# A change to a kernel

A Trainium2 kernel in Tile. Each change is traced through the code before it is run; then its result is given, and at the end why.

## The inputs

From the reference program:

~~~python
D_MODEL = 1024
BATCH = 1
SEQ = 128
DEPTH = 2
DEC_BATCH = 1
DEC_SEQ = 512
PAST_LEN = 128
GRID_W = 64
N_MIXERS = 2
N_CONV_LAYERS = (DEPTH + 1) // 2
N_SSD_LAYERS = DEPTH // 2
CONV_WIDTH = 2 * D_MODEL
CONV_K = 31
SSD_INNER = 2 * D_MODEL
SSD_HEAD_DIM = 64
SSD_HEADS = SSD_INNER // SSD_HEAD_DIM
SSD_GROUPS = 4
D_STATE = 128
SSD_CONV_K = 5
CHUNK = 128
XBC_DIM = SSD_INNER + 2 * SSD_GROUPS * D_STATE
SSD_PROJ_DIM = SSD_INNER + XBC_DIM + 2 * SSD_HEADS
EPS = 1e-6
kernel_name = 'conv_ssd_hybrid_diffusion_step'
_drawn_inputs = setup_inputs
def setup_inputs(seed: int = 0) -> dict:
    key = jax.random.key(seed)
    ks = jax.random.split(key, 32)
    f32 = jnp.float32
    nc, ns = N_CONV_LAYERS, N_SSD_LAYERS
    def nrm(k, shape, s):
        return jax.random.normal(k, shape, f32) * s
    def dt_bias(k):
        dt = jnp.exp(jax.random.uniform(k, (ns, SSD_HEADS), f32, math.log(1e-3), math.log(1e-1)))
        return dt + jnp.log(-jnp.expm1(-dt))
    state_shape = (DEC_BATCH, ns, SSD_HEADS, SSD_HEAD_DIM, D_STATE)
    return {
        'x_prompt': nrm(ks[0], (BATCH, SEQ, D_MODEL), 1.0),
        'x_sample': nrm(ks[1], (DEC_BATCH, DEC_SEQ, D_MODEL), 1.0),
        'state_fwd': nrm(ks[2], state_shape, 0.5),
        'state_bwd': nrm(ks[3], state_shape, 0.5),
        'c': nrm(ks[4], (DEC_BATCH, D_MODEL), 1.0),
        'c_ctx': nrm(ks[5], (D_MODEL,), 1.0),
        'ada_w': nrm(ks[6], (DEPTH, D_MODEL, 3 * D_MODEL), 0.5 * D_MODEL ** -0.5),
        'ada_b': nrm(ks[7], (DEPTH, 3 * D_MODEL), 0.02),
        'norm_g': 1.0 + nrm(ks[8], (DEPTH, D_MODEL), 0.1),
        'conv_w_in': nrm(ks[9], (nc, D_MODEL, 3 * CONV_WIDTH), D_MODEL ** -0.5),
        'conv_b_in': nrm(ks[10], (nc, 3 * CONV_WIDTH), 0.02),
        'conv_w_dw': nrm(ks[11], (nc, CONV_K, CONV_WIDTH), CONV_K ** -0.5),
        'conv_b_dw': nrm(ks[12], (nc, CONV_WIDTH), 0.02),
        'conv_ln_g': 1.0 + nrm(ks[13], (nc, CONV_WIDTH), 0.1),
        'conv_ln_b': nrm(ks[14], (nc, CONV_WIDTH), 0.02),
        'conv_w_out': nrm(ks[15], (nc, CONV_WIDTH, D_MODEL), CONV_WIDTH ** -0.5),
        'ssd_w_in': nrm(ks[16], (ns, D_MODEL, SSD_PROJ_DIM), D_MODEL ** -0.5),
        'ssd_w_conv': nrm(ks[17], (ns, SSD_CONV_K, XBC_DIM), SSD_CONV_K ** -0.5),
        'ssd_b_conv': nrm(ks[18], (ns, XBC_DIM), 0.02),
        'ssd_dt_bias_f': dt_bias(ks[19]),
        'ssd_dt_bias_b': dt_bias(ks[20]),
        'ssd_a_log_f': jnp.log(jax.random.uniform(ks[21], (ns, SSD_HEADS), f32, 1.0, 16.0)),
        'ssd_a_log_b': jnp.log(jax.random.uniform(ks[22], (ns, SSD_HEADS), f32, 1.0, 16.0)),
        'ssd_d': 1.0 + nrm(ks[23], (ns, SSD_HEADS), 0.1),
        'ssd_norm_g': 1.0 + nrm(ks[24], (ns, SSD_INNER), 0.1),
        'ssd_w_out': nrm(ks[25], (ns, SSD_INNER, D_MODEL), SSD_INNER ** -0.5),
        'final_norm_g': 1.0 + nrm(ks[26], (D_MODEL,), 0.1),
    }
def setup_inputs(seed=0):
    import zlib
    import numpy as np
    out = dict(_drawn_inputs(seed))
    spreads = {}
    factors = {'conv_b_in': 8.0, 'conv_b_dw': 6.715, 'conv_ln_b': 8.0, 'ssd_d': 5.682}
    for name, (base, spread) in spreads.items():
        noise = np.random.default_rng([zlib.crc32(name.encode()), seed]).standard_normal(out[name].shape)
        drawn = base * np.exp(spread * noise) if base else spread * noise
        out[name] = jnp.asarray(drawn.astype(out[name].dtype))
    for name, factor in factors.items():
        out[name] = (out[name] * factor).astype(out[name].dtype)
    return out
~~~

## The kernel

This version passes the check below. Parts that the changes do not touch are left out, as marked.

~~~python
from contextlib import ExitStack
import concourse.bass as bass
import concourse.tile as tile
from concourse import mybir
from concourse._compat import with_exitstack
F32 = mybir.dt.float32
F32R = mybir.dt.float32r
I32 = mybir.dt.int32
AF = mybir.ActivationFunctionType
ALU = mybir.AluOpType
P = 128
NT = 640
NP = 128
HN = 320
KD = 8
EPS = 1e-6
CK = 31
NH = 32
NG = 4
PW = 642
_C = {}
_n = 0
# ... lines 23 to 29 left out
NCST = _n
@with_exitstack
def trunk(ctx: ExitStack, tc: tile.TileContext, a: dict):
    nc = tc.nc
    PSUM = bass.MemoryType.PSUM
    gp = ctx.enter_context(tc.tile_pool(name="gp", bufs=1))
    dr = ctx.enter_context(tc.tile_pool(name="dr", bufs=1, space=bass.MemoryType.DRAM))
    V, S, G, T = nc.vector, nc.scalar, nc.gpsimd, nc.tensor
    cst = gp.tile([P, NCST], F32, name="cst")
    nc.sync.dma_start(out=cst, in_=a["cst"])
    def c(name, i=0, n=1):
        o = _C[name][0] + i
        return cst[:, o : o + n]
    eye = c("eye", 0, 128)
    ones = gp.tile([P, P], F32, name="ones")
    V.memset(ones, 1.0)
    epsb = gp.tile([P, 1], F32, name="epsb")
    V.memset(epsb, EPS)
    x = []
    for k in range(KD):
        t = gp.tile([P, NT], F32, name=f"x{k}")
        nc.sync.dma_start(out=t, in_=a["x"][:, k, :])
        x.append(t)
    def split_w(src, n, sub, pool=gp, bufs=(2, 3, 3)):
        wf = pool.tile([P, 1024], F32, tag="wf", bufs=bufs[0], name="wf")
        nc.sync.dma_start(out=wf[:, :n], in_=src)
        wh = pool.tile([P, 1024], F32R, tag="wh", bufs=bufs[1], name="wh")
        S.copy(out=wh[:, :n], in_=wf[:, :n])
        wl = pool.tile([P, 1024], F32R, tag="wl", bufs=bufs[2], name="wl")
        sub.tensor_sub(out=wl[:, :n], in0=wf[:, :n], in1=wh[:, :n].bitcast(F32))
        return wh, wl
    sc32 = gp.tile([P, KD, 2], F32, name="sc32")
    S.activation(out=sc32, in_=c("cond", 0, 16).rearrange("p (k c) -> p k c", c=2), func=AF.Silu)
    scr = gp.tile([P, KD, 4], F32R, name="scr")
    S.copy(out=scr[:, :, 0:2], in_=sc32)
    V.tensor_sub(out=scr[:, :, 2:4], in0=sc32, in1=scr[:, :, 0:2].bitcast(F32))
    mod = [gp.tile([P, 24, 2], F32, name=f"mod{l}") for l in range(2)]
    def ada_block(l, q, ptile, sub, **kw):
        ps = ptile("ada_ps")
        for kh in range(2):
            wh, wl = split_w(a["w_ada"][l, q, kh], 1024, sub, **kw)
            for k4 in range(4):
                k = kh * 4 + k4
                T.matmul(ps[0:4, 0:256], lhsT=scr[:, k, :], rhs=wh[:, k4 * 256 : k4 * 256 + 256], start=k == 0, stop=False)
                T.matmul(ps[0:4, 0:256], lhsT=scr[:, k, :], rhs=wl[:, k4 * 256 : k4 * 256 + 256], start=False, stop=k == 7)
        row = gp.tile([4, 256], F32, tag="ada_row", bufs=1, name="ada_row")
        V.tensor_copy(out=row, in_=ps[0:4, 0:256])
        ps2 = ptile("ada_ps2")
        for j in range(2):
            T.matmul(ps2[:, 2 * j : 2 * j + 2], lhsT=row[:, j * 128 : j * 128 + 128], rhs=c("sel", 0, 2)[0:4, :], start=True, stop=True)
        for j in range(2):
            V.tensor_scalar(out=mod[l][:, 2 * q + j, :], in0=ps2[:, 2 * j : 2 * j + 2], scalar1=c("ada_b", 24 * l + 2 * q + j), scalar2=None, op0=ALU.add)
    gsc = [gp.tile([P, KD, 2], F32, name=f"gsc{l}") for l in range(2)]
    def ada_scale(l, k):
        V.tensor_scalar(out=gsc[l][:, k, :], in0=mod[l][:, 8 + k, :], scalar1=1.0, scalar2=c(f"ng{l}", k), op0=ALU.add, op1=ALU.mult)
    def dense(ps, wh, wl, wcol, hi, lo, k, first, last):
        ws, wls = wh[:, wcol : wcol + 128], wl[:, wcol : wcol + 128]
        for n, (w, h) in enumerate(((ws, hi), (ws, lo), (wls, hi))):
            for b in range(2):
                T.matmul(ps[b][:, 0:HN], lhsT=w, rhs=h[:, b * HN : b * HN + HN], start=first and n == 0, stop=last and n == 2)
    def dense_all(ps, wh, wl, tiles, wofs):
        nk = len(tiles)
        for b in range(2):
            for k, (hi, lo) in enumerate(tiles):
                ws, wls = wh[:, wofs[k] : wofs[k] + 128], wl[:, wofs[k] : wofs[k] + 128]
                for n, (w, t) in enumerate(((ws, hi), (ws, lo), (wls, hi))):
                    T.matmul(ps[b][:, 0:HN], lhsT=w, rhs=t[:, b * HN : b * HN + HN], start=k == 0 and n == 0, stop=k == nk - 1 and n == 2)
    SEGS = ((0, 0, 0, 128), (0, 128, 1, 192), (1, 0, 1, 320))
    def rms_rstd(tiles, ptile, ttile):
        acc = ttile("rms_acc")
        S.activation(out=acc, in_=tiles[0], func=AF.Square)
        for k in range(1, KD):
            sq = ttile("rms_sq")
            S.activation(out=sq, in_=tiles[k], func=AF.Square)
            V.tensor_add(out=acc, in0=acc, in1=sq)
        rs = ttile("rms_rs")
        for b in range(2):
            ps = ptile("rms_ps")
            T.matmul(ps[:, 0:HN], lhsT=ones, rhs=acc[:, b * HN : b * HN + HN], start=True, stop=True)
            S.activation(out=rs[:, b * HN : b * HN + HN], in_=ps[:, 0:HN], func=AF.Sqrt, scale=1.0 / 1024, bias=epsb)
            V.reciprocal(out=rs[:, b * HN : b * HN + HN], in_=rs[:, b * HN : b * HN + HN])
        return rs
    def hbuf(name, dt=F32R):
        return gp.tile([P, NT], dt, tag="hT", bufs=16, name=name)
    def modulate(l, k, rs, ttile):
        t = ttile("modt")
        V.tensor_mul(out=t, in0=x[k], in1=rs)
        V.tensor_scalar(out=t[:, 0:NP], in0=t[:, 0:NP], scalar1=gsc[l][:, k, 0:1], scalar2=mod[l][:, k, 0:1], op0=ALU.mult, op1=ALU.add)
        V.tensor_scalar(out=t[:, NP:NT], in0=t[:, NP:NT], scalar1=gsc[l][:, k, 1:2], scalar2=mod[l][:, k, 1:2], op0=ALU.mult, op1=ALU.add)
        hi, lo = hbuf("h_hi"), hbuf("h_lo")
        S.copy(out=hi, in_=t)
        V.tensor_sub(out=lo, in0=t, in1=hi.bitcast(F32))
        return hi, lo
    first = {}
    h = []
    pa_ctx = ExitStack()
    pp = pa_ctx.enter_context(tc.tile_pool(name="l0ps", bufs=1, space=PSUM))
    def pada(name):
        return pp.tile([P, 512], F32, tag="ada", bufs=2, name=name)
    def mm(name):
        return [pp.tile([P, 512], F32, tag="mm", bufs=4, name=f"{name}{b}") for b in range(2)]
    with tc.tile_pool(name="sp", bufs=1) as sp:
        def stt(name):
            return sp.tile([P, NT], F32, tag="st", bufs=6, name=name)
        rs0 = rms_rstd(x, pada, stt)
        first = [(g, mm(f"u{g}_")) for g in (16, 0)]
# ... lines 136 to 147 left out
    with tc.tile_pool(name="l0", bufs=1) as lp:
        def cs(name, dt=F32):
            return lp.tile([P, NT], dt, tag="cs", bufs=32, name=name)
        vp = []
        for i in range(4):
            t = lp.tile([P, 158], F32, name=f"vp{i}")
            G.memset(t, 0.0)
            vp.append(t)
        s1 = lp.tile([P, NT], F32, name="s1")
        s2 = lp.tile([P, NT], F32, name="s2")
        def in_tile(mt):
            ps = mm(f"u{mt}_")
            wh, wl = split_w(a["w_in1"][mt], 1024, G)
            dense_all(ps, wh, wl, h, [k * 128 for k in range(KD)])
            return ps
        cv = [None] * 16
        def gate(i, psg, psa):
            sg = lp.tile([P, NT], F32, tag="tm", bufs=2, name="sg")
            for b in range(2):
                S.activation(out=sg[:, b * HN : b * HN + HN], in_=psg[b][:, 0:HN], func=AF.Sigmoid, bias=c("b_in", 16 + i))
            v = lp.tile([P, 512], F32, tag="v", bufs=3, name="v")
            vq = vp[i % 4]
            ba = c("b_in", i)
            V.scalar_tensor_tensor(out=vq[:, 15:143], in0=psa[0][:, 0:128], scalar=ba, in1=sg[:, 0:128], op0=ALU.add, op1=ALU.mult)
            V.scalar_tensor_tensor(out=v[:, 0:192], in0=psa[0][:, 128:320], scalar=ba, in1=sg[:, 128:320], op0=ALU.add, op1=ALU.mult)
            V.scalar_tensor_tensor(out=v[:, 192:512], in0=psa[1][:, 0:320], scalar=ba, in1=sg[:, 320:640], op0=ALU.add, op1=ALU.mult)
            return v, vq
        def conv(i, v, vq):
            def w(tap):
                return c("w_dw", i * CK + tap)
            acc = pp.tile([P, 512], F32, tag="cva", bufs=2, name="cva")
            S.activation(out=acc, in_=v, func=AF.Identity, scale=w(15), bias=c("b_dw", i))
            a3 = acc.rearrange("p (r w) -> p r w", w=64)
            v3 = v.rearrange("p (r w) -> p r w", w=64)
            out = cs(f"cv{i}")
            for tap in range(CK):
                d = tap - 15
                if d == 0:
                    continue
                lo, hi = max(0, -d), min(64, 64 - d)
                V.scalar_tensor_tensor(out=a3[:, :, lo:hi], in0=v3[:, :, lo + d : hi + d], scalar=w(tap), in1=a3[:, :, lo:hi], op0=ALU.mult, op1=ALU.add)
            S.copy(out=out[:, NP:NT], in_=acc)
            NB = 5
            acp = None
            for r in range(0, 30, NB):
                pr = lp.tile([P, NB, 128], F32, tag="pr", bufs=3, name="pr")
                for j in range(NB):
                    S.activation(out=pr[:, j, :], in_=vq[:, r + j : r + j + 128], func=AF.Copy, scale=w(r + j))
                if acp is None:
                    acp = pr
                else:
                    G.tensor_add(out=acp, in0=acp, in1=pr)
            last = lp.tile([P, 128], F32, tag="prl", bufs=1, name="prl")
            S.activation(out=last, in_=vq[:, 30:158], func=AF.Identity, scale=w(30), bias=c("b_dw", i))
            G.tensor_add(out=acp[:, 0:2, :], in0=acp[:, 0:2, :], in1=acp[:, 2:4, :])
            G.tensor_add(out=last, in0=last, in1=acp[:, 4, :])
            G.tensor_add(out=acp[:, 0, :], in0=acp[:, 0, :], in1=acp[:, 1, :])
            G.tensor_add(out=out[:, 0:NP], in0=last, in1=acp[:, 0, :])
            if i == 0:
                G.tensor_copy(out=s1, in_=out)
                S.activation(out=s2, in_=out, func=AF.Square)
            else:
                G.tensor_add(out=s1, in0=s1, in1=out)
                sq = lp.tile([P, NT], F32, tag="tm", bufs=2, name="sq")
                S.activation(out=sq, in_=out, func=AF.Square)
                G.tensor_add(out=s2, in0=s2, in1=sq)
            cv[i] = out
        sz = [None] * 16
        for blk in range(4):
            for i in range(4 * blk, 4 * blk + 4):
                if i == 0:
                    psg, psa = first[0][1], first[1][1]
                else:
                    psg = in_tile(16 + i)
                    psa = in_tile(i)
                conv(i, *gate(i, psg, psa))
            for i in range(4 * blk, 4 * blk + 4):
                ps = in_tile(32 + i)
                sz[i] = cs(f"sz{i}")
                for b in range(2):
                    S.activation(out=sz[i][:, b * HN : b * HN + HN], in_=ps[b][:, 0:HN], func=AF.Silu, bias=c("b_in", 32 + i))
            ada_block(0, 8 + blk, pada, G)
        for q in range(8):
            ada_block(1, q, pada, V)
        for k in range(KD):
            ada_scale(1, k)
        mu = lp.tile([P, NT], F32, tag="tm", bufs=2, name="mu")
        rl = lp.tile([P, NT], F32, tag="tm", bufs=2, name="rl")
# ... lines 236 to 261 left out
        po1 = pa_ctx.enter_context(tc.tile_pool(name="o1ps", bufs=1, space=PSUM))
        def mm(name):
            return [po1.tile([P, 512], F32, tag="mm", bufs=6, name=f"{name}{b}") for b in range(2)]
        for pi, (m0, nm) in enumerate(((0, 3), (3, 3), (6, 2))):
            pss = [mm(f"o{m0 + j}_") for j in range(nm)]
            for kp in range(8):
                wh, wl = split_w(a[f"w_out1_{pi}"][kp], 2 * nm * 128, G)
# ... lines 269 to 272 left out
            for j in range(nm):
                m = m0 + j
                for b, col, cd, n in SEGS:
                    o = b * HN + col
                    V.scalar_tensor_tensor(out=x[m][:, o : o + n], in0=pss[j][b][:, col : col + n], scalar=mod[0][:, 16 + m, cd : cd + 1], in1=x[m][:, o : o + n], op0=ALU.mult, op1=ALU.add)
    pa_ctx.close()
    with tc.tile_pool(name="l1", bufs=1) as lp, tc.tile_pool(name="l1ps", bufs=1, space=PSUM) as pp:
        def pm(name):
            return pp.tile([P, 512], F32, tag="mm", bufs=3, name=name)
        def mm(name):
            return [pm(f"{name}{b}") for b in range(2)]
        def t2k(name):
            return lp.tile([P, 656], F32, tag="t2k", bufs=3, name=name)
        def tnt(name):
            return t2k(name)[:, 0:NT]
# ... lines 288 to 292 left out
        def in_tile(name, src):
            ps = mm(name)
            wh, wl = split_w(src, 1024, V)
            dense_all(ps, wh, wl, h, [k * 128 for k in range(KD)])
            return ps
        for q in range(8, 12):
            ada_block(1, q, pm, V)
        msk = lp.tile([P, P], I32, name="msk")
        nc.sync.dma_start(out=msk, in_=a["msk"])
        R = slice(0, 64)
        cols1 = [lp.tile([P, P], F32, name=f"cols1_{ch}") for ch in range(5)]
        cols2 = [lp.tile([P, P], F32, name=f"cols2_{ch}") for ch in range(5)]
        decb = lp.tile([P, 64, 5], F32, name="decb")
        acd = dr.tile([64, NT], F32, name="acd")
        decd = dr.tile([64, 5], F32, name="decd")
        if True:
            pdt = in_tile("dt", a["w_dt"])
            def tr(name):
                if name in ("xr", "rp", "e", "q"):
                    return lp.tile([P, NT], F32, tag="yhl", bufs=4, name=name)
                return lp.tile([P, NT], F32, tag="gf", bufs=5, name=name)
            xr, rp, e, q, t, u = (tr(n) for n in ("xr", "rp", "e", "q", "t", "u"))
            xr, rp, e, q, t, u = (z[R, :] for z in (xr, rp, e, q, t, u))
            for b in range(2):
                S.activation(out=xr[:, b * HN : b * HN + HN], in_=pdt[b][R, 0:HN], func=AF.Identity, bias=c("dtb")[R, :])
            V.tensor_scalar(out=rp, in0=xr, scalar1=0.0, scalar2=None, op0=ALU.max)
            V.scalar_tensor_tensor(out=e, in0=xr, scalar=-1.0, in1=xr, op0=ALU.mult, op1=ALU.min)
            S.activation(out=e, in_=e, func=AF.Exp)
            V.tensor_scalar(out=q, in0=e, scalar1=2.0, scalar2=None, op0=ALU.add)
# ... lines 322 to 336 left out
            an = lp.tile([P, 1], F32, name="an")
# ... lines 338 to 361 left out
            de = lp.tile([P, 5], F32, name="de")
# ... lines 363 to 366 left out
            for ch in range(5):
                for stk, cols in ((stk1, cols1), (stk2, cols2)):
                    pt = pp.tile([P, 512], F32, tag="tr", bufs=1, name="pt")
# ... lines 370 to 372 left out
        for i in range(2):
            t = lp.tile([P, 646], F32, name=f"up{i}")
# ... lines 375 to 379 left out
        def xbc(name, j, tag, bufs):
            ps = in_tile(name, a["w_xbc"][j])
            u = up[nup[0] % 2]
            nup[0] += 1
            S.copy(out=u[:, 2:130], in_=ps[0][:, 0:128])
            S.copy(out=u[:, 132:324], in_=ps[0][:, 128:320])
            S.copy(out=u[:, 324:644], in_=ps[1][:, 0:320])
            acc = t2k("cacc")[:, 0:PW]
            S.activation(out=acc, in_=u[:, 0:PW], func=AF.Identity, scale=c("w_c", j * 5), bias=c("b_c", j))
            for d in range(1, 5):
                V.scalar_tensor_tensor(out=acc, in0=u[:, d : d + PW], scalar=c("w_c", j * 5 + d), in1=acc, op0=ALU.mult, op1=ALU.add)
            o = lp.tile([P, PW], F32, tag=tag, bufs=bufs, name=name)
            S.activation(out=o, in_=acc, func=AF.Silu)
            return o
        def cofs(ch):
            return 0 if ch == 0 else 2 + ch * 128
        D8 = lambda ap: ap.rearrange("p (h q) -> p h q", h=8)
        def bc64(cols, o):
            return cols[:, o : o + 8].unsqueeze(2).broadcast_to([P, 8, 64])
        grp = {}
        def phase_a(g):
            xt = [lp.tile([P, 512], F32, tag="xt", bufs=10, name=f"xt{g}_{ch}") for ch in range(5)]
            for j in range(4):
                xs = xbc("xs", 4 * g + j, "xs", 1)
                pt = pp.tile([P, 512], F32, tag="tr", bufs=1, name="ptx")
# ... lines 405 to 408 left out
                pt = pp.tile([P, 512], F32, tag="tr", bufs=1, name="ptx4")
# ... lines 410 to 412 left out
            B = xbc("B", 16 + g, "bc", 2)
            Bt = lp.tile([P, 5, 128], F32, tag="Bt", bufs=1, name="Bt")
            for c0, c1 in ((0, 4), (4, 5)):
                pt = pp.tile([P, 512], F32, tag="tr", bufs=1, name="ptb")
# ... lines 417 to 420 left out
            C = xbc("C", 20 + g, "bc", 2)
            grp[g] = (xt, B, Bt, C, None)
            yield
        def phase_z(g):
            xt, B, Bt, C, _ = grp[g]
            zs = [lp.tile([P, 512], F32, tag="zs", bufs=5, name=f"zs{g}_{ch}") for ch in range(5)]
            for hf in range(2):
                ws = [split_w(a["w_z"][2 * g + hf, kh], 1024, V) for kh in range(2)]
                for ch in range(5):
                    ps = pm("pz")
                    for k in range(KD):
                        wh, wl = ws[k // 4]
                        o = (k % 4) * 256
                        for n, (st, mv) in enumerate(((h[k][0], wh), (h[k][0], wl), (h[k][1], wh))):
                            T.matmul(ps[:, 0:256], lhsT=st[:, ch * 128 : ch * 128 + 128], rhs=mv[:, o : o + 256], start=k == 0 and n == 0, stop=k == 7 and n == 2)
                    S.activation(out=zs[ch][:, hf * 256 : hf * 256 + 256], in_=ps[:, 0:256], func=AF.Silu)
                    if ch % 2:
                        yield
                yield
            grp[g] = (xt, B, Bt, C, zs)
        def phase_b(g):
# ... lines 442 to 444 left out
            for st, key, c0 in ((sf, "st_f", 1), (sb, "st_b", 4)):
                st[c0] = lp.tile([P, 512], F32, tag="st", bufs=7, name=f"{key}{c0}")
                nc.sync.dma_start(out=st[c0], in_=a[key][g])
            def chunk_state(ch, back):
                xw = lp.tile([P, 512], F32, tag="xw", bufs=2, name="xw")
                G.tensor_mul(out=D8(xw), in0=D8(xt[ch]), in1=bc64(cols2[ch], 32 * back + o8))
                ps = pp.tile([P, 512], F32, tag="b", bufs=4, name="pst")
                T.matmul(ps, lhsT=Bt[:, ch, :], rhs=xw, start=True, stop=True)
                return ps
            def chain(step, back):
                st = sb if back else sf
                ch = 4 - step if back else 1 + step
                nx = ch - 1 if back else ch + 1
                ps = chunk_state(ch, back)
                st[nx] = lp.tile([P, 512], F32, tag="st", bufs=7, name="stn")
                dec = decb[:, 32 * back + o8 : 32 * back + o8 + 8, ch].unsqueeze(2).broadcast_to([P, 8, 64])
                G.tensor_mul(out=D8(st[nx]), in0=D8(st[ch]), in1=dec)
                V.tensor_add(out=st[nx], in0=st[nx], in1=ps)
            def final_prompt(back):
                ps = chunk_state(0, back)
                o = lp.tile([P, 512], F32, tag="st", bufs=7, name="stp")
                S.copy(out=o, in_=ps)
                nc.sync.dma_start(out=a["o_st"][back, g], in_=o)
            ssq = lp.tile([P, 5], F32, tag="ssq", bufs=2, name="ssq")
            def chunk_y(ch):
                l0 = cofs(ch)
                gfs = []
                for hq in range(2):
                    gf = lp.tile([P, 4, 128], F32, tag="gf", bufs=5, name="gf")
                    gb = lp.tile([P, 4, 128], F32, tag="gf", bufs=5, name="gb")
                    for gt, o in ((gf, o8 + 4 * hq), (gb, 32 + o8 + 4 * hq)):
                        nc.sync.dma_start(out=gt, in_=acd[o : o + 4, ch * 128 : ch * 128 + 128].unsqueeze(0).broadcast_to([P, 4, 128]))
                        G.tensor_sub(out=gt, in0=gt, in1=cols1[ch][:, o : o + 4].unsqueeze(2).broadcast_to([P, 4, 128]))
                    V.copy_predicated(out=gf, mask=msk.unsqueeze(1).broadcast_to([P, 4, 128]), data=gb)
                    S.activation(out=gf, in_=gf, func=AF.Exp)
                    gfs.append(gf)
                pcb = pp.tile([P, 512], F32, tag="b", bufs=4, name="pcb")
                T.matmul(pcb[:, 0:128], lhsT=B[:, l0 : l0 + 128], rhs=C[:, l0 : l0 + 128], start=True, stop=True)
                for gf in gfs:
                    V.tensor_mul(out=gf, in0=gf, in1=pcb[:, 0:128].unsqueeze(1).broadcast_to([P, 4, 128]))
                cbd = lp.tile([P, 1], F32, tag="cbd", bufs=2, name="cbd")
                junk = lp.tile([P, 128], F32, tag="junk", bufs=1, name="junk")
                V.scalar_tensor_tensor(out=junk, in0=pcb[:, 0:128], scalar=1.0, in1=eye, op0=ALU.mult, op1=ALU.mult, accum_out=cbd)
                co = lp.tile([P, 8], F32, tag="co", bufs=2, name="co")
                V.scalar_tensor_tensor(out=co, in0=cols2[ch][:, 96 + o8 : 104 + o8], scalar=cbd, in1=c("d", o8, 8), op0=ALU.mult, op1=ALU.add)
                y = lp.tile([P, 512], F32, tag="y", bufs=2, name="y")
                G.tensor_mul(out=D8(y), in0=D8(xt[ch]), in1=co.unsqueeze(2).broadcast_to([P, 8, 64]))
                py = pp.tile([P, 512], F32, tag="b", bufs=4, name="py")
                for hh in range(8):
                    T.matmul(py[:, hh * 64 : hh * 64 + 64], lhsT=gfs[hh // 4][:, hh % 4, :], rhs=xt[ch][:, hh * 64 : hh * 64 + 64], start=True, stop=True)
                V.tensor_add(out=y, in0=y, in1=py)
                if ch:
                    for st, o in ((sf, 64 + o8), (sb, 96 + o8)):
                        po = pp.tile([P, 512], F32, tag="b", bufs=4, name="po")
                        T.matmul(po, lhsT=C[:, l0 : l0 + 128], rhs=st[ch], start=True, stop=True)
                        yo = lp.tile([P, 512], F32, tag="yo", bufs=2, name="yo")
                        V.tensor_mul(out=D8(yo), in0=D8(po), in1=bc64(cols1[ch], o))
                        G.tensor_add(out=y, in0=y, in1=yo)
                zs = grp[g][4]
                V.tensor_mul(out=zs[ch], in0=zs[ch], in1=y)
                sq = lp.tile([P, 512], F32, tag="yo", bufs=2, name="ysq")
                S.activation(out=sq, in_=zs[ch], func=AF.Square, accum_out=ssq[:, ch : ch + 1])
            for s in range(3):
                chain(s, 0)
                chain(s, 1)
                yield
# ... lines 511 to 513 left out
            for ch in range(5):
# ... lines 515 to 522 left out
            for j in range(4):
                gj = c("sn_g", 4 * g + j)
                if g < 3:
                    hi = lp.tile([P, NT], F32R, tag="yhl", bufs=4, name="yh")
                    lo = lp.tile([P, NT], F32R, tag="yhl", bufs=4, name="yl")
                else:
                    hi, lo = hbuf("yh"), hbuf("yl")
                for c0, c1 in ((0, 4), (4, 5)):
                    pt = pp.tile([P, 512], F32, tag="tr", bufs=1, name="pty")
                    n = (c1 - c0) * 128
                    for ch in range(c0, c1):
                        T.transpose(pt[:, (ch - c0) * 128 : (ch - c0) * 128 + 128], zs[ch][:, j * 128 : j * 128 + 128], eye)
                    sl = slice(c0 * 128, c1 * 128)
                    S.activation(out=hi[:, sl], in_=pt[:, 0:n], func=AF.Copy, scale=gj)
                    V.scalar_tensor_tensor(out=lo[:, sl], in0=pt[:, 0:n], scalar=gj, in1=hi[:, sl].bitcast(F32), op0=ALU.mult, op1=ALU.subtract)
                yh.append(hi)
                yl.append(lo)
                yield
            grp[g] = (yh, yl)
        def out2(g):
            yh, yl = grp[g]
            for hf in range(2):
                tiles = [(yh[2 * hf + k], yl[2 * hf + k]) for k in range(2)]
                for mq in range(2):
                    wh, wl = split_w(a["w_out2"][g, hf, mq], 1024, V)
                    for j in range(4):
                        m = 4 * mq + j
                        ps = [pp.tile([P, 512], F32, tag="b", bufs=4, name=f"o2{b}") for b in range(2)]
                        dense_all(ps, wh, wl, tiles, [k * 512 + j * 128 for k in range(2)])
                        for b, col, cd, n in SEGS:
                            o = b * HN + col
                            V.scalar_tensor_tensor(out=x[m][:, o : o + n], in0=ps[b][:, col : col + n], scalar=mod[1][:, 16 + m, cd : cd + 1], in1=x[m][:, o : o + n], op0=ALU.mult, op1=ALU.add)
                        if j % 2:
                            yield
        def drive(main, other, most=99):
            for _ in main:
                if most:
                    next(other, None)
                    most -= 1
        def rest(*gens):
            for g in gens:
                for _ in g:
                    pass
# ... lines 566 to 579 left out
def layout(inp):
# ... lines 581 to 584 left out
    xa = np.concatenate([f["x_prompt"][0], f["x_sample"][0]], axis=0)
    z["x"] = con(xa.reshape(NT, KD, P).transpose(2, 1, 0))
    z["w_ada"] = con(f["ada_w"].reshape(2, 2, 4, P, 12, 256).transpose(0, 4, 1, 3, 2, 5)).reshape(2, 12, 2, P, 1024)
    z["w_in1"] = con(f["conv_w_in"][0].reshape(KD, P, 48, 128).transpose(2, 1, 0, 3)).reshape(48, P, 1024)
# ... lines 589 to 600 left out
    cs = np.zeros((P, NCST), np.float32)
    def put(name, arr):
        lo, hi = _C[name]
        cs[: arr.shape[0], lo:hi] = arr
    def cols(v):
        return v.reshape(-1, P).T
# ... lines 607 to 629 left out
OUTS = {"o_y": (P, KD, NT), "o_st": (2, NG, P, 512)}
def unlayout(o_y, o_st):
    import numpy as np
    y = np.ascontiguousarray(o_y.transpose(2, 1, 0)).reshape(NT, 1024)
    st = np.ascontiguousarray(o_st.reshape(2, NG, P, 8, 64).transpose(0, 1, 3, 4, 2)).reshape(2, 1, 1, NH, 64, 128)
    return (
        np.ascontiguousarray(y[:NP].reshape(1, NP, 1024)),
        np.ascontiguousarray(y[NP:].reshape(1, NT - NP, 1024)),
        st[0],
        st[1],
    )
def kernel(**inputs):
# ... lines 642 to 646 left out
    for n, v in arrays.items():
        aps[n] = nc.dram_tensor(n, v.shape, mybir.dt.from_np(v.dtype), kind="ExternalInput").ap()
    for n, s in OUTS.items():
        aps[n] = nc.dram_tensor(n, s, F32, kind="ExternalOutput").ap()
# ... lines 651 to 655 left out
~~~

## The check

Each version is built for the chip and then run in the instruction-level simulator with its race detector on. The run must end, and the outputs must be finite and agree with the reference within bounds. A version can fail by a data race, a semaphore race, a deadlock, NaN or inf, wrong values, a read of memory that it has not written, or a refusal by the build. The simulator fills memory that was never written with NaN and refuses most reads of bytes that still belong to an earlier tile. Tile gives a tile its slot at its first write; tiles of one tag take their slots in the order in which the code first writes them, while other ready work may be reordered; a deadlock over slots is found when the kernel is built. The race detector takes semaphore waits and drains, with what follows from them, as order. Queue order serves between TensorE's matmuls and transposes, except in the row-tile case below; on another engine it does not order a compute instruction's write after an earlier compute instruction's read, whatever the distance. It also counts as data races, when nothing orders them, two engines on one PSUM bank and 32-partition quadrant, reads included; two matmuls from different row tiles of one tiling mode into one bank and quadrant; and two Pool instructions in which different Q7 cores both read or both write the same 16 partitions, the cores being counted from each operand's start partition. A wait on an engine's compute instruction covers its earlier compute instructions. Most reads of SBUF or PSUM bytes last written under another tensor's name are refused, padding included.

## Change 1, to the kernel above

~~~diff
--- before.py
+++ after.py
@@ -86,15 +86,23 @@
         ws, wls = wh[:, wcol : wcol + 128], wl[:, wcol : wcol + 128]
         for n, (w, h) in enumerate(((ws, hi), (ws, lo), (wls, hi))):
             for b in range(2):
-                T.matmul(ps[b][:, 0:HN], lhsT=w, rhs=h[:, b * HN : b * HN + HN], start=first and n == 0, stop=last and n == 2)
-    def dense_all(ps, wh, wl, tiles, wofs):
+                T.matmul(ps[:, b, 0:HN], lhsT=w, rhs=h[:, b * HN : b * HN + HN], start=first and n == 0, stop=last and n == 2)
+    EVEN = ((0, HN, 0), (HN, NT, 0))
+    ODD = ((0, 384, 0), (384, NT, 128))
+    def dense_all(ps, wh, wl, tiles, wofs, banks=EVEN):
         nk = len(tiles)
-        for b in range(2):
+        for b, (t0, t1, at) in enumerate(banks):
             for k, (hi, lo) in enumerate(tiles):
                 ws, wls = wh[:, wofs[k] : wofs[k] + 128], wl[:, wofs[k] : wofs[k] + 128]
                 for n, (w, t) in enumerate(((ws, hi), (ws, lo), (wls, hi))):
-                    T.matmul(ps[b][:, 0:HN], lhsT=w, rhs=t[:, b * HN : b * HN + HN], start=k == 0 and n == 0, stop=k == nk - 1 and n == 2)
-    SEGS = ((0, 0, 0, 128), (0, 128, 1, 192), (1, 0, 1, 320))
+                    T.matmul(ps[:, b, at : at + t1 - t0], lhsT=w, rhs=t[:, t0:t1], start=k == 0 and n == 0, stop=k == nk - 1 and n == 2)
+    SEGS = ((0, slice(0, 64)), (1, slice(64, HN)))
+    def halves(t):
+        return t.rearrange("p (b n) -> p b n", b=2)
+    def gated_residual(l, m, ps):
+        for cd, sl in SEGS:
+            xv = halves(x[m])[:, :, sl]
+            V.scalar_tensor_tensor(out=xv, in0=ps[:, :, sl], scalar=mod[l][:, 16 + m, cd : cd + 1], in1=xv, op0=ALU.mult, op1=ALU.add)
     def rms_rstd(tiles, ptile, ttile):
         acc = ttile("rms_acc")
         S.activation(out=acc, in_=tiles[0], func=AF.Square)
@@ -114,20 +122,23 @@
     def modulate(l, k, rs, ttile):
         t = ttile("modt")
         V.tensor_mul(out=t, in0=x[k], in1=rs)
-        V.tensor_scalar(out=t[:, 0:NP], in0=t[:, 0:NP], scalar1=gsc[l][:, k, 0:1], scalar2=mod[l][:, k, 0:1], op0=ALU.mult, op1=ALU.add)
-        V.tensor_scalar(out=t[:, NP:NT], in0=t[:, NP:NT], scalar1=gsc[l][:, k, 1:2], scalar2=mod[l][:, k, 1:2], op0=ALU.mult, op1=ALU.add)
+        o = ttile("modo") if l else t
+        for cd, sl in SEGS:
+            tv = halves(t)[:, :, sl]
+            ov = tv if l == 0 else halves(o[:, 0:NP] if cd == 0 else o[:, NP:NT])
+            V.tensor_scalar(out=ov, in0=tv, scalar1=gsc[l][:, k, cd : cd + 1], scalar2=mod[l][:, k, cd : cd + 1], op0=ALU.mult, op1=ALU.add)
         hi, lo = hbuf("h_hi"), hbuf("h_lo")
-        S.copy(out=hi, in_=t)
-        V.tensor_sub(out=lo, in0=t, in1=hi.bitcast(F32))
+        S.copy(out=hi, in_=o)
+        V.tensor_sub(out=lo, in0=o, in1=hi.bitcast(F32))
         return hi, lo
     first = {}
     h = []
     pa_ctx = ExitStack()
     pp = pa_ctx.enter_context(tc.tile_pool(name="l0ps", bufs=1, space=PSUM))
     def pada(name):
-        return pp.tile([P, 512], F32, tag="ada", bufs=2, name=name)
+        return pp.tile([P, 512], F32, tag="ada", bufs=1, name=name)
     def mm(name):
-        return [pp.tile([P, 512], F32, tag="mm", bufs=4, name=f"{name}{b}") for b in range(2)]
+        return pp.tile([P, 2, 512], F32, tag="mm", bufs=2, name=name)
     with tc.tile_pool(name="sp", bufs=1) as sp:
         def stt(name):
             return sp.tile([P, NT], F32, tag="st", bufs=6, name=name)
@@ -148,11 +159,6 @@
     with tc.tile_pool(name="l0", bufs=1) as lp:
         def cs(name, dt=F32):
             return lp.tile([P, NT], dt, tag="cs", bufs=32, name=name)
-        vp = []
-        for i in range(4):
-            t = lp.tile([P, 158], F32, name=f"vp{i}")
-            G.memset(t, 0.0)
-            vp.append(t)
         s1 = lp.tile([P, NT], F32, name="s1")
         s2 = lp.tile([P, NT], F32, name="s2")
         def in_tile(mt):
@@ -161,48 +167,61 @@
             dense_all(ps, wh, wl, h, [k * 128 for k in range(KD)])
             return ps
         cv = [None] * 16
+        eb = []
+        for i in range(4):
+            t = lp.tile([P, 2, 30], F32, name=f"eb{i}")
+            G.memset(t, 0.0)
+            eb.append(t)
         def gate(i, psg, psa):
             sg = lp.tile([P, NT], F32, tag="tm", bufs=2, name="sg")
-            for b in range(2):
-                S.activation(out=sg[:, b * HN : b * HN + HN], in_=psg[b][:, 0:HN], func=AF.Sigmoid, bias=c("b_in", 16 + i))
-            v = lp.tile([P, 512], F32, tag="v", bufs=3, name="v")
-            vq = vp[i % 4]
-            ba = c("b_in", i)
-            V.scalar_tensor_tensor(out=vq[:, 15:143], in0=psa[0][:, 0:128], scalar=ba, in1=sg[:, 0:128], op0=ALU.add, op1=ALU.mult)
-            V.scalar_tensor_tensor(out=v[:, 0:192], in0=psa[0][:, 128:320], scalar=ba, in1=sg[:, 128:320], op0=ALU.add, op1=ALU.mult)
-            V.scalar_tensor_tensor(out=v[:, 192:512], in0=psa[1][:, 0:320], scalar=ba, in1=sg[:, 320:640], op0=ALU.add, op1=ALU.mult)
-            return v, vq
-        def conv(i, v, vq):
-            def w(tap):
-                return c("w_dw", i * CK + tap)
-            acc = pp.tile([P, 512], F32, tag="cva", bufs=2, name="cva")
-            S.activation(out=acc, in_=v, func=AF.Identity, scale=w(15), bias=c("b_dw", i))
-            a3 = acc.rearrange("p (r w) -> p r w", w=64)
-            v3 = v.rearrange("p (r w) -> p r w", w=64)
-            out = cs(f"cv{i}")
-            for tap in range(CK):
+            S.activation(out=halves(sg), in_=psg[:, :, 0:HN], func=AF.Sigmoid, bias=c("b_in", 16 + i))
+            v = lp.tile([P, NT], F32, tag="v", bufs=4, name="v")
+            V.scalar_tensor_tensor(out=halves(v), in0=psa[:, :, 0:HN], scalar=c("b_in", i), in1=halves(sg), op0=ALU.add, op1=ALU.mult)
+            return i, v
+        def w_dw(i, tap):
+            return c("w_dw", i * CK + tap)
+        def rows(t):
+            return t.rearrange("p (r w) -> p r w", w=64)
+        def conv(items, npool):
+            order = sorted((t for t in range(CK) if t != 15), key=lambda t: -abs(t - 15))
+            late, taps = order[:npool], order[npool:]
+            accp = pp.tile([P, 1536], F32, tag="cva", bufs=1, name="cva")
+            accs = [accp[:, n * NT : n * NT + NT] for n in range(len(items))]
+            for (i, v), acc in zip(items, accs):
+                S.activation(out=acc, in_=v, func=AF.Identity, scale=w_dw(i, 15), bias=c("b_dw", i))
+            for tap in taps:
                 d = tap - 15
-                if d == 0:
-                    continue
                 lo, hi = max(0, -d), min(64, 64 - d)
-                V.scalar_tensor_tensor(out=a3[:, :, lo:hi], in0=v3[:, :, lo + d : hi + d], scalar=w(tap), in1=a3[:, :, lo:hi], op0=ALU.mult, op1=ALU.add)
-            S.copy(out=out[:, NP:NT], in_=acc)
-            NB = 5
-            acp = None
-            for r in range(0, 30, NB):
-                pr = lp.tile([P, NB, 128], F32, tag="pr", bufs=3, name="pr")
-                for j in range(NB):
-                    S.activation(out=pr[:, j, :], in_=vq[:, r + j : r + j + 128], func=AF.Copy, scale=w(r + j))
-                if acp is None:
-                    acp = pr
-                else:
-                    G.tensor_add(out=acp, in0=acp, in1=pr)
-            last = lp.tile([P, 128], F32, tag="prl", bufs=1, name="prl")
-            S.activation(out=last, in_=vq[:, 30:158], func=AF.Identity, scale=w(30), bias=c("b_dw", i))
-            G.tensor_add(out=acp[:, 0:2, :], in0=acp[:, 0:2, :], in1=acp[:, 2:4, :])
-            G.tensor_add(out=last, in0=last, in1=acp[:, 4, :])
-            G.tensor_add(out=acp[:, 0, :], in0=acp[:, 0, :], in1=acp[:, 1, :])
-            G.tensor_add(out=out[:, 0:NP], in0=last, in1=acp[:, 0, :])
+                for (i, v), acc in zip(items, accs):
+                    V.scalar_tensor_tensor(out=rows(acc)[:, :, lo:hi], in0=rows(v)[:, :, lo + d : hi + d], scalar=w_dw(i, tap), in1=rows(acc)[:, :, lo:hi], op0=ALU.mult, op1=ALU.add)
+            for (i, v), acc in zip(items, accs):
+                out = cv[i]
+                e = eb[i % 4]
+                S.copy(out=e[:, 0, 14:29], in_=v[:, HN : HN + 15])
+                S.copy(out=e[:, 1, 0:15], in_=v[:, 49:64])
+                ea = e[:, :, :]
+                win = bass.AP(tensor=ea.tensor, offset=ea.offset, ap=[list(ea.ap[0]), [30, 2], [1, 15], [1, 15]])
+                wa = w_dw(i, 16)
+                wv = bass.AP(tensor=wa.tensor, offset=wa.offset, ap=[list(wa.ap[0]), [-16, 2], [1, 15], [0, 15]])
+                pr = lp.tile([P, 2, 15, 15], F32, tag="pr", bufs=1, name="seam")
+                G.tensor_tensor(out=pr, in0=win, in1=wv, op=ALU.mult)
+                for a0, a1, n in ((0, 8, 7), (0, 4, 4), (0, 2, 2), (0, 1, 1)):
+                    G.tensor_add(out=pr[:, :, a0 : a0 + n, :], in0=pr[:, :, a0 : a0 + n, :], in1=pr[:, :, a1 : a1 + n, :])
+                tps = []
+                for tap in late:
+                    d = tap - 15
+                    lo, hi = max(0, -d), min(64, 64 - d)
+                    tp = lp.tile([P, 10, 51], F32, tag="tp", bufs=3, name="tp")
+                    S.activation(out=tp[:, :, 0 : hi - lo], in_=rows(v)[:, :, lo + d : hi + d], func=AF.Copy, scale=w_dw(i, tap))
+                    tps.append((tp, lo, hi))
+                S.copy(out=out, in_=acc)
+                for tp, lo, hi in tps:
+                    G.tensor_add(out=rows(out)[:, :, lo:hi], in0=rows(out)[:, :, lo:hi], in1=tp[:, :, 0 : hi - lo])
+                oa = out[:, 49:64]
+                seam = bass.AP(tensor=oa.tensor, offset=oa.offset, ap=[list(oa.ap[0]), [HN - 49, 2], [1, 15]])
+                G.tensor_add(out=seam, in0=seam, in1=pr[:, :, 0, :])
+        def ln_sums(i):
+            out = cv[i]
             if i == 0:
                 G.tensor_copy(out=s1, in_=out)
                 S.activation(out=s2, in_=out, func=AF.Square)
@@ -211,22 +230,28 @@
                 sq = lp.tile([P, NT], F32, tag="tm", bufs=2, name="sq")
                 S.activation(out=sq, in_=out, func=AF.Square)
                 G.tensor_add(out=s2, in0=s2, in1=sq)
-            cv[i] = out
         sz = [None] * 16
-        for blk in range(4):
-            for i in range(4 * blk, 4 * blk + 4):
-                if i == 0:
-                    psg, psa = first[0][1], first[1][1]
-                else:
-                    psg = in_tile(16 + i)
-                    psa = in_tile(i)
-                conv(i, *gate(i, psg, psa))
-            for i in range(4 * blk, 4 * blk + 4):
+        def gated(i):
+            if i == 0:
+                psg, psa = first[0][1], first[1][1]
+            else:
+                psg, psa = in_tile(16 + i), in_tile(i)
+            return gate(i, psg, psa)
+        items = [gated(0), gated(1)]
+        for p in range(8):
+            nxt = [gated(2 * p + 2), gated(2 * p + 3)] if p < 7 else []
+            for i in (2 * p, 2 * p + 1):
+                cv[i] = cs(f"cv{i}")
+            conv(items, 4 if p < 7 else 0)
+            for i in (2 * p, 2 * p + 1):
                 ps = in_tile(32 + i)
                 sz[i] = cs(f"sz{i}")
-                for b in range(2):
-                    S.activation(out=sz[i][:, b * HN : b * HN + HN], in_=ps[b][:, 0:HN], func=AF.Silu, bias=c("b_in", 32 + i))
-            ada_block(0, 8 + blk, pada, G)
+                S.activation(out=halves(sz[i]), in_=ps[:, :, 0:HN], func=AF.Silu, bias=c("b_in", 32 + i))
+            for i in (2 * p, 2 * p + 1):
+                ln_sums(i)
+            if p % 2:
+                ada_block(0, 8 + p // 2, pada, G)
+            items = nxt
         for q in range(8):
             ada_block(1, q, pada, V)
         for k in range(KD):
@@ -261,7 +286,7 @@
         pa_ctx.close()
         po1 = pa_ctx.enter_context(tc.tile_pool(name="o1ps", bufs=1, space=PSUM))
         def mm(name):
-            return [po1.tile([P, 512], F32, tag="mm", bufs=6, name=f"{name}{b}") for b in range(2)]
+            return po1.tile([P, 2, 512], F32, tag="mm", bufs=4, name=name)
         for pi, (m0, nm) in enumerate(((0, 3), (3, 3), (6, 2))):
             pss = [mm(f"o{m0 + j}_") for j in range(nm)]
             for kp in range(8):
@@ -272,15 +297,13 @@
                         dense(pss[j], wh, wl, (k2 * nm + j) * 128, yh[k], yl[k], k, k == 0, k == 15)
             for j in range(nm):
                 m = m0 + j
-                for b, col, cd, n in SEGS:
-                    o = b * HN + col
-                    V.scalar_tensor_tensor(out=x[m][:, o : o + n], in0=pss[j][b][:, col : col + n], scalar=mod[0][:, 16 + m, cd : cd + 1], in1=x[m][:, o : o + n], op0=ALU.mult, op1=ALU.add)
+                gated_residual(0, m, pss[j])
     pa_ctx.close()
     with tc.tile_pool(name="l1", bufs=1) as lp, tc.tile_pool(name="l1ps", bufs=1, space=PSUM) as pp:
         def pm(name):
-            return pp.tile([P, 512], F32, tag="mm", bufs=3, name=name)
+            return pp.tile([P, 512], F32, tag="b", bufs=3, name=name)
         def mm(name):
-            return [pm(f"{name}{b}") for b in range(2)]
+            return pp.tile([P, 2, 512], F32, tag="mm", bufs=2, name=name)
         def t2k(name):
             return lp.tile([P, 656], F32, tag="t2k", bufs=3, name=name)
         def tnt(name):
@@ -293,7 +316,7 @@
         def in_tile(name, src):
             ps = mm(name)
             wh, wl = split_w(src, 1024, V)
-            dense_all(ps, wh, wl, h, [k * 128 for k in range(KD)])
+            dense_all(ps, wh, wl, h, [k * 128 for k in range(KD)], ODD)
             return ps
         for q in range(8, 12):
             ada_block(1, q, pm, V)
@@ -313,8 +336,8 @@
                 return lp.tile([P, NT], F32, tag="gf", bufs=5, name=name)
             xr, rp, e, q, t, u = (tr(n) for n in ("xr", "rp", "e", "q", "t", "u"))
             xr, rp, e, q, t, u = (z[R, :] for z in (xr, rp, e, q, t, u))
-            for b in range(2):
-                S.activation(out=xr[:, b * HN : b * HN + HN], in_=pdt[b][R, 0:HN], func=AF.Identity, bias=c("dtb")[R, :])
+            S.activation(out=xr[:, 0:NP], in_=pdt[R, 0, 0:NP], func=AF.Identity, bias=c("dtb")[R, :])
+            S.activation(out=halves(xr[:, NP:NT]), in_=pdt[R, :, 128:384], func=AF.Identity, bias=c("dtb")[R, :])
             V.tensor_scalar(out=rp, in0=xr, scalar1=0.0, scalar2=None, op0=ALU.max)
             V.scalar_tensor_tensor(out=e, in0=xr, scalar=-1.0, in1=xr, op0=ALU.mult, op1=ALU.min)
             S.activation(out=e, in_=e, func=AF.Exp)
@@ -381,9 +404,8 @@
             ps = in_tile(name, a["w_xbc"][j])
             u = up[nup[0] % 2]
             nup[0] += 1
-            S.copy(out=u[:, 2:130], in_=ps[0][:, 0:128])
-            S.copy(out=u[:, 132:324], in_=ps[0][:, 128:320])
-            S.copy(out=u[:, 324:644], in_=ps[1][:, 0:320])
+            S.copy(out=u[:, 2:130], in_=ps[:, 0, 0:NP])
+            S.copy(out=halves(u[:, 132:644]), in_=ps[:, :, 128:384])
             acc = t2k("cacc")[:, 0:PW]
             S.activation(out=acc, in_=u[:, 0:PW], func=AF.Identity, scale=c("w_c", j * 5), bias=c("b_c", j))
             for d in range(1, 5):
@@ -421,18 +443,28 @@
             C = xbc("C", 20 + g, "bc", 2)
             grp[g] = (xt, B, Bt, C, None)
             yield
+        def chunk_cols(t, ch):
+            if ch == 0:
+                return halves(t)[:, :, 0:64]
+            o = HN * ((ch - 1) // 2) + 64 + 128 * ((ch - 1) % 2)
+            return t[:, o : o + 128]
+        last_tr = {}
         def phase_z(g):
+            hold = ExitStack()
             xt, B, Bt, C, _ = grp[g]
             zs = [lp.tile([P, 512], F32, tag="zs", bufs=5, name=f"zs{g}_{ch}") for ch in range(5)]
             for hf in range(2):
                 ws = [split_w(a["w_z"][2 * g + hf, kh], 1024, V) for kh in range(2)]
                 for ch in range(5):
                     ps = pm("pz")
+                    if g and ch == 0 and hf == 0:
+                        hold.enter_context(tc.issue_after(last_tr[g - 1].ins))
                     for k in range(KD):
                         wh, wl = ws[k // 4]
                         o = (k % 4) * 256
                         for n, (st, mv) in enumerate(((h[k][0], wh), (h[k][0], wl), (h[k][1], wh))):
                             T.matmul(ps[:, 0:256], lhsT=st[:, ch * 128 : ch * 128 + 128], rhs=mv[:, o : o + 256], start=k == 0 and n == 0, stop=k == 7 and n == 2)
+                    hold.close()
                     S.activation(out=zs[ch][:, hf * 256 : hf * 256 + 256], in_=ps[:, 0:256], func=AF.Silu)
                     if ch % 2:
                         yield
@@ -448,7 +480,7 @@
             def chunk_state(ch, back):
                 xw = lp.tile([P, 512], F32, tag="xw", bufs=2, name="xw")
                 G.tensor_mul(out=D8(xw), in0=D8(xt[ch]), in1=bc64(cols2[ch], 32 * back + o8))
-                ps = pp.tile([P, 512], F32, tag="b", bufs=4, name="pst")
+                ps = pp.tile([P, 512], F32, tag="b", bufs=3, name="pst")
                 T.matmul(ps, lhsT=Bt[:, ch, :], rhs=xw, start=True, stop=True)
                 return ps
             def chain(step, back):
@@ -478,7 +510,7 @@
                     V.copy_predicated(out=gf, mask=msk.unsqueeze(1).broadcast_to([P, 4, 128]), data=gb)
                     S.activation(out=gf, in_=gf, func=AF.Exp)
                     gfs.append(gf)
-                pcb = pp.tile([P, 512], F32, tag="b", bufs=4, name="pcb")
+                pcb = pp.tile([P, 512], F32, tag="b", bufs=3, name="pcb")
                 T.matmul(pcb[:, 0:128], lhsT=B[:, l0 : l0 + 128], rhs=C[:, l0 : l0 + 128], start=True, stop=True)
                 for gf in gfs:
                     V.tensor_mul(out=gf, in0=gf, in1=pcb[:, 0:128].unsqueeze(1).broadcast_to([P, 4, 128]))
@@ -489,13 +521,13 @@
                 V.scalar_tensor_tensor(out=co, in0=cols2[ch][:, 96 + o8 : 104 + o8], scalar=cbd, in1=c("d", o8, 8), op0=ALU.mult, op1=ALU.add)
                 y = lp.tile([P, 512], F32, tag="y", bufs=2, name="y")
                 G.tensor_mul(out=D8(y), in0=D8(xt[ch]), in1=co.unsqueeze(2).broadcast_to([P, 8, 64]))
-                py = pp.tile([P, 512], F32, tag="b", bufs=4, name="py")
+                py = pp.tile([P, 512], F32, tag="b", bufs=3, name="py")
                 for hh in range(8):
                     T.matmul(py[:, hh * 64 : hh * 64 + 64], lhsT=gfs[hh // 4][:, hh % 4, :], rhs=xt[ch][:, hh * 64 : hh * 64 + 64], start=True, stop=True)
                 V.tensor_add(out=y, in0=y, in1=py)
                 if ch:
                     for st, o in ((sf, 64 + o8), (sb, 96 + o8)):
-                        po = pp.tile([P, 512], F32, tag="b", bufs=4, name="po")
+                        po = pp.tile([P, 512], F32, tag="b", bufs=3, name="po")
                         T.matmul(po, lhsT=C[:, l0 : l0 + 128], rhs=st[ch], start=True, stop=True)
                         yo = lp.tile([P, 512], F32, tag="yo", bufs=2, name="yo")
                         V.tensor_mul(out=D8(yo), in0=D8(po), in1=bc64(cols1[ch], o))
@@ -506,12 +538,13 @@
                 S.activation(out=sq, in_=zs[ch], func=AF.Square, accum_out=ssq[:, ch : ch + 1])
             for s in range(3):
                 chain(s, 0)
-                chain(s, 1)
                 yield
             for back in range(2):
                 final_prompt(back)
             yield
-            for ch in range(5):
+            for s, ch in enumerate((4, 3, 2, 1, 0)):
+                if s < 3:
+                    chain(s, 1)
                 chunk_y(ch)
                 yield
             zs = grp[g][4]
@@ -531,10 +564,14 @@
                     pt = pp.tile([P, 512], F32, tag="tr", bufs=1, name="pty")
                     n = (c1 - c0) * 128
                     for ch in range(c0, c1):
-                        T.transpose(pt[:, (ch - c0) * 128 : (ch - c0) * 128 + 128], zs[ch][:, j * 128 : j * 128 + 128], eye)
-                    sl = slice(c0 * 128, c1 * 128)
-                    S.activation(out=hi[:, sl], in_=pt[:, 0:n], func=AF.Copy, scale=gj)
-                    V.scalar_tensor_tensor(out=lo[:, sl], in0=pt[:, 0:n], scalar=gj, in1=hi[:, sl].bitcast(F32), op0=ALU.mult, op1=ALU.subtract)
+                        last_tr[g] = T.transpose(pt[:, (ch - c0) * 128 : (ch - c0) * 128 + 128], zs[ch][:, j * 128 : j * 128 + 128], eye)
+                    for ch in range(c0, c1):
+                        pv = pt[:, (ch - c0) * 128 : (ch - c0) * 128 + 128]
+                        ho, lw = chunk_cols(hi, ch), chunk_cols(lo, ch)
+                        if ch == 0:
+                            pv = halves(pv)
+                        S.activation(out=ho, in_=pv, func=AF.Copy, scale=gj)
+                        V.scalar_tensor_tensor(out=lw, in0=pv, scalar=gj, in1=ho.bitcast(F32), op0=ALU.mult, op1=ALU.subtract)
                 yh.append(hi)
                 yl.append(lo)
                 yield
@@ -547,11 +584,9 @@
                     wh, wl = split_w(a["w_out2"][g, hf, mq], 1024, V)
                     for j in range(4):
                         m = 4 * mq + j
-                        ps = [pp.tile([P, 512], F32, tag="b", bufs=4, name=f"o2{b}") for b in range(2)]
+                        ps = mm("o2")
                         dense_all(ps, wh, wl, tiles, [k * 512 + j * 128 for k in range(2)])
-                        for b, col, cd, n in SEGS:
-                            o = b * HN + col
-                            V.scalar_tensor_tensor(out=x[m][:, o : o + n], in0=ps[b][:, col : col + n], scalar=mod[1][:, 16 + m, cd : cd + 1], in1=x[m][:, o : o + n], op0=ALU.mult, op1=ALU.add)
+                        gated_residual(1, m, ps)
                         if j % 2:
                             yield
         def drive(main, other, most=99):
@@ -582,7 +617,7 @@
     f = {k: np.asarray(v) for k, v in inp.items()}
     con = np.ascontiguousarray
     z = {}
-    xa = np.concatenate([f["x_prompt"][0], f["x_sample"][0]], axis=0)
+    xa = np.concatenate([f["x_prompt"].reshape(2, 64, 1024), f["x_sample"].reshape(2, 256, 1024)], axis=1)
     z["x"] = con(xa.reshape(NT, KD, P).transpose(2, 1, 0))
     z["w_ada"] = con(f["ada_w"].reshape(2, 2, 4, P, 12, 256).transpose(0, 4, 1, 3, 2, 5)).reshape(2, 12, 2, P, 1024)
     z["w_in1"] = con(f["conv_w_in"][0].reshape(KD, P, 48, 128).transpose(2, 1, 0, 3)).reshape(48, P, 1024)
@@ -630,11 +665,11 @@
 OUTS = {"o_y": (P, KD, NT), "o_st": (2, NG, P, 512)}
 def unlayout(o_y, o_st):
     import numpy as np
-    y = np.ascontiguousarray(o_y.transpose(2, 1, 0)).reshape(NT, 1024)
+    y = np.ascontiguousarray(o_y.transpose(2, 1, 0)).reshape(2, HN, 1024)
     st = np.ascontiguousarray(o_st.reshape(2, NG, P, 8, 64).transpose(0, 1, 3, 4, 2)).reshape(2, 1, 1, NH, 64, 128)
     return (
-        np.ascontiguousarray(y[:NP].reshape(1, NP, 1024)),
-        np.ascontiguousarray(y[NP:].reshape(1, NT - NP, 1024)),
+        np.ascontiguousarray(y[:, :64]).reshape(1, NP, 1024),
+        np.ascontiguousarray(y[:, 64:]).reshape(1, NT - NP, 1024),
         st[0],
         st[1],
     )
~~~

### Trace

1. The hunks, in order.
 - `dense`, `dense_all`: PSUM results become `ps[:, b, ...]`, with bank maps `EVEN` and `ODD`.
 - `SEGS`, `halves`, `gated_residual`: tokens are regrouped into two halves of 320.
 - `modulate`: a second tile "modo" when l=1.
 - `l0ps`: `ada` 2→1, `mm` two 2-bank tiles, `cva` one tile of 1536.
 - `vp` goes and `eb` comes in; `gate`, `conv` and the layer-0 loop are rewritten with tags `v` (4), `pr` (1), `tp` (3).
 - `o1ps`: `mm` four 2-bank tiles.
 - `l1ps`: `pm` moves into tag `b` (3), `mm` two 2-bank tiles.
 - `xbc` and the dt read use the `ODD` layout.
 - `phase_z` gains `issue_after`; `phase_b` defers the backward chain; `chunk_cols` permutes yh/yl.
 - `layout` and `unlayout` permute the tokens.

2. Token order. `xa` is (2, 320, 1024): each half has 64 prompt then 256 sample tokens. `SEGS` gives cond 0 to columns 0:64 of each half and cond 1 to 64:320. `unlayout` takes `y[:, :64]` as prompt and `y[:, 64:]` as sample, which inverts it exactly.

3. PSUM totals. Layer 0: 1 + 2·2 + 3 = 8 banks. `o1ps`, opened after `pa_ctx.close()`: 4·2 = 8. Layer 1: `b` 3 + `mm` 4 + `tr` 1 = 8. All fit exactly. Each matmul must stay inside one bank: `EVEN` writes 0:320; `ODD` writes 0:384 in bank 0 and 128:384 in bank 1, all below 512.

4. `ada` with one slot. In `ada_block`, `V.tensor_copy(out=row, in_=ps[0:4, 0:256])` is the last read of `ps`, before `ps2` is first written. In `rms_rstd` each `ps` is read by its Sqrt before the next. The users in lines 236 to 261 are left out, so nothing is claimed about them.

5. Layer 1 order. `modulate(1, ...)` reads `halves(t)[:, :, 0:64]` into `halves(o[:, 0:128])` and the rest into `halves(o[:, 128:640])`, so h is in natural order. `ODD` puts tokens 0:384 in bank 0 and 384:640 at 128:384 of bank 1. Then `ps[:, 0, 0:NP]` is the prompt and `ps[:, :, 128:384]` is tokens 128:384 and 384:640. `u[:, 132:644]` receives 2×256, the same cells as before. If the ttile is `tnt`, its three slots hold rs, modt and modo; modt is free once modo is written, so the next modt is not stuck.

6. Conv rows. `v` has ten rows of 64: row 0 is prompt 0..63, row 5 prompt 64..127, the others are grid rows. The row-wise taps are right for the samples and omit only the prompt's crossings. Does the seam supply them? Side 0, output 49+o, tap 16+j needs input 50+o+j, which is second-half index o+j−14; `e[:, 0, 14:29]` holds `v[:, 320:335]`, so `e[0, o+j]` matches. Side 1, output 64+o, tap j needs 49+o+j; `e[:, 1, 0:15]` holds `v[:, 49:64]`. The rest is zero by `G.memset(t, 0.0)`, so every byte of the windows was written. The highest window index is 30+28 = 58 of 60. Weight step −16 from tap 16 gives taps 0..14. The tree adds 8..14 to 0..6, then 4, 2, 1: all fifteen. `seam` steps 271, from 49 to 320. The values hold.

7. Legality there. `win`, `wv` and `pr` have three free dimensions and dim 0 is the tensor's partition step; every Pool operand is SBUF. The Trainium skill (SBUF) states that partitions come from dim 0 alone, and these patterns comply. The skill does not say how a builder treats a negative step; it records such a read working on VectorE.

8. `accp` in three banks: acc0 is 0:640, acc1 640:1280, so both use bank 1. Can ScalarE initialise or copy one while VectorE works on the other? They belong to one tensor, and Tile serialises any same-bank pair of engines within a tensor. The Trainium skill (PSUM) warns that even reads collide, which that ordering covers. Every `scalar_tensor_tensor` has one PSUM input.

9. `tp`: four late taps, three slots. The fourth activation needs the first `tp` released by `G.tensor_add(out=rows(out)...)`, which needs `S.copy(out=out, in_=acc)`, written later on the same engine. Is this a cycle? The copy is not in tag `tp` and its inputs are ready, so it may be scheduled first. The add then frees slot 0 and tap 4 gets it. Widths are 49 or 50, within 51; reads cover exactly what was written. At p=7 `late` is empty.

10. Other layer-0 slots. At p=0, v0..v3 fill four slots; at p=1, v4 takes v0's after conv 0; at p=7 `nxt` is empty. `cs` holds 16 cv + 16 sz = 32. `psg` is released after its sigmoid and `psa` after its product, so two `mm` tiles suffice. `tm` order is sg, sg, sq, sq, and no sg waits for its own pair's sq.

11. SBUF is close, so in bytes: x 20480, hT 40960, wf/wh/wl 32768, cs 81920, s1/s2 5120, tm 5120, v 10240, eb 960, pr 1800, tp 6120: 205488. ones, sc32, scr, mod, gsc, ada_row and epsb add about 2244: 207732. The limit is about 212992, leaving 5260 for `cst` and hidden tiles. `cst` from its visible and likely columns is near 1000 floats, 4000 bytes. Growth over the old version is 19120 − 16864 = 2256. It appears to fit by about 1 KB; lines 23 to 29 and 236 to 261 prevent certainty.

12. `st`, seven slots: sf1, sb4, sf2, sf3, sf4, stp, stp fill them. sb3 and sb2 take the stp slots after their output DMAs; sb1 takes one freed by `chunk_y(4)`. Reads: y4 uses sf4 and sb4; y3 uses sb3 from `chain(0, 1)`; y2 uses sb2; y1 uses sb1. No state is read before it exists.

13. `b` with three slots: a `pst` waiting for its st slot waits only on a DMA or an earlier chunk. pcb, py and po each drain before the next is indispensable.

14. `issue_after(last_tr[g - 1].ins)`: entered and closed with no yield between, so only those matmuls get the edge. The `zs` slots of group g already need the transposes of g−1, so the edge points the same way. The driver (566 to 579) is left out; if it traced `phase_z(g)` before `phase_b(g-1)` ended, the key would be missing.

15. `chunk_cols`: ch 0 → 0:64 and 320:384; ch 1..4 → 64, 192, 384, 512, each 128 wide. All 640 columns are written, and they match `gated_residual`. Tile orders the ScalarE and VectorE reads of `pt`.

16. Weighing: no fault is established. What remains is the SBUF margin, the hand-built patterns, and a cycle over `tp` should ScalarE not overtake. The riskiest new access is `win`, closed by `G.memset(t, 0.0)` and the two `S.copy` writes into `e`. The forecast is a pass.

Verdict before the run: it passes the check (chance of passing: 76 in 100).

### Result

The version passed the check.

## Why change 1 passed

A near version deadlocked:

~~~text
DeadlockException: Deadlock detected!
Tile gb_7173 (needed by I-7176, InstDMACopy from kernel.py::508) is waiting for a slot of tag 'gf' of pool 'l1' (bufs=5); all of that tag's slots are held by gf_6928, gf_6936, gf_7045, gf_7053, gf_7172.
Tile stn_6687 (needed by I-6688, InstTensorTensor from kernel.py::493) is waiting for a slot of tag 'st' of pool 'l1' (bufs=7); all of that tag's slots are held by st_b4_6567, st_f1_6565, stn_6574, stn_6581, stn_6640, stn_6647, stn_6680.
Tile pz_6768 (needed by I-6769, InstMatmult from kernel.py::466) is waiting for a slot of tag 'b' of pool 'l1ps' (bufs=3); all of that tag's slots are held by pst_6685, pst_6756, pst_6763.
[cut]
~~~

From that version to this one:

~~~diff
--- before.py
+++ after.py
@@ -539,10 +539,11 @@
             for s in range(3):
                 chain(s, 0)
-                chain(s, 1)
                 yield
             for back in range(2):
                 final_prompt(back)
             yield
-            for ch in range(5):
+            for s, ch in enumerate((4, 3, 2, 1, 0)):
+                if s < 3:
+                    chain(s, 1)
                 chunk_y(ch)
                 yield
~~~

The change cuts tag "b" from four slots to three and puts `pm`, hence pz, into it; "st" keeps seven. The danger is a `pst` that holds a "b" slot while it waits for a state slot.

In the near version two loads and six chain steps make eight states before any `chunk_y`: `sf` 1 to 4 and `sb` 4 to 1. Seven fill "st", as the message lists (st_b4, st_f1, five stn). The eighth, stn_6687, waits, so pst_6685 cannot be drained. The two `final_prompt` results queue behind it; the message shows pst_6756 and pst_6763 holding the other "b" slots. pz_6768, and with it pcb and po, gets none, so `chunk_y` cannot free a state. The full "gf" tag is likely a consequence.

In this version `for s in range(3)` makes only forward states: five states plus two stp fill "st". The stp tiles leave by DMA, `sb[3]` and `sb[2]` take those slots, and `chunk_y(4)` frees two more before `sb[1]`.

The starting kernel had the same chain order but four "b" slots and pz in "mm"; the fourth slot likely let `chunk_y` reach `st=sf` and free a state (reasoned, not run). The rule is the check's: slots at first write, one tag in code order.

On a chip. No chip run of this version is shown, and a pass in the simulator leaves that open.

The trace in hindsight. Step 12 decides it: its seven tiles and their releases recount correctly, and step 13 adds that a `pst` waits "only on a DMA or an earlier chunk", though it never names pz as a user of the tag.

Two details are false. Step 10 says "`tm` order is sg, sg, sq, sq". Through p=0, with the two made before the loop, it is four sg then one sq, since `if i == 0` makes none; at p=7 there are two sq and no sg. Step 14 says that the key would be missing if `phase_z(g)` were traced before `phase_b(g-1)` ended; `last_tr[g]` is set at the first transpose, so the key is missing only before that.

The byte sum, 205488 + 2244 = 207732, and the growth of 2256 recount correctly. The pass settles the SBUF margin, the `tp` cycle, the negative step's acceptance by the build, and the `last_tr` key. Steps 4, 5, 11 and 14 rested on left-out lines: the `ada` users, the ttile, `cst`, the driver.

To carry over. When a change shrinks a PSUM tag or adds a user to it, count the results that can sit in it waiting for slots of a second tag, and check that the work which frees that second tag can still get a slot.
